# A change to a kernel

A Trainium2 kernel in raw Bass. Each change is traced through the code before it is run; then its result is given, and at the end why.

## The inputs

From the reference program:

~~~python
D_MODEL = 1024
BATCH = 1
SEQ = 256
DEPTH = 4
CTX_LEN = 256
GRID_W = 64
N_MIXERS = 3
EPS = 1e-6
NA_HEADS = 16
NA_HEAD_DIM = D_MODEL // NA_HEADS
NA_KH = 8
NA_KW = 16
NA_SCALE = NA_HEAD_DIM ** -0.5
RET_HEADS = 4
RET_QK_DIM = D_MODEL // RET_HEADS
RET_V_DIM = 2 * D_MODEL // RET_HEADS
RET_CHUNK = 128
ROPE_BASE = 10000.0
CONV_WIDTH = 31
FFN_HIDDEN = 2816
FFN_CONV_WIDTH = 3
N_NA_LAYERS = (DEPTH + 2) // 3
N_RET_LAYERS = (DEPTH + 1) // 3
N_CONV_LAYERS = DEPTH // 3
kernel_name = 'hybrid_na_retnet_conformer_dit'
F32 = jnp.float32
_drawn_inputs = setup_inputs
def setup_inputs(seed: int = 0) -> dict:
    key = jax.random.key(seed)
    ks = iter(jax.random.split(key, 48))
    D = D_MODEL
    def nrm(shape, scale):
        return jax.random.normal(next(ks), shape, F32) * scale
    base_logit = jnp.log(jnp.power(2.0, 5.0 + jnp.arange(RET_HEADS, dtype=F32)) - 1.0)
    return {
        'x': nrm((BATCH, SEQ, D), 1.0),
        'c': nrm((BATCH, D), 1.0),
        'ctx': nrm((BATCH, CTX_LEN, D), 1.0),
        'c_ctx': nrm((D,), 1.0),
        'ada_w': nrm((DEPTH, D, 6 * D), D ** -0.5),
        'ada_b': nrm((DEPTH, 6 * D), 0.02),
        'norm_mix': 1.0 + nrm((DEPTH, D), 0.1),
        'norm_ffn': 1.0 + nrm((DEPTH, D), 0.1),
        'na_w_qkv': nrm((N_NA_LAYERS, D, 3 * D), D ** -0.5),
        'na_w_o': nrm((N_NA_LAYERS, D, D), D ** -0.5),
        'na_q_gain': 1.0 + nrm((N_NA_LAYERS, NA_HEAD_DIM), 0.1),
        'na_k_gain': 1.0 + nrm((N_NA_LAYERS, NA_HEAD_DIM), 0.1),
        'na_rpb': nrm((N_NA_LAYERS, NA_HEADS, 2 * NA_KH - 1, 2 * NA_KW - 1), 0.1),
        'ret_w_q': nrm((N_RET_LAYERS, D, RET_HEADS * RET_QK_DIM), D ** -0.5),
        'ret_w_k': nrm((N_RET_LAYERS, D, RET_HEADS * RET_QK_DIM), D ** -0.5),
        'ret_w_v': nrm((N_RET_LAYERS, D, RET_HEADS * RET_V_DIM), D ** -0.5),
        'ret_w_g': nrm((N_RET_LAYERS, D, RET_HEADS * RET_V_DIM), D ** -0.5),
        'ret_w_o': nrm((N_RET_LAYERS, RET_HEADS * RET_V_DIM, D), (RET_HEADS * RET_V_DIM) ** -0.5),
        'ret_gn_gain': 1.0 + nrm((N_RET_LAYERS, RET_HEADS * RET_V_DIM), 0.1),
        'ret_decay_logit': base_logit + nrm((N_RET_LAYERS, 2, RET_HEADS), 0.1),
        'cv_w_pw1': nrm((N_CONV_LAYERS, D, 2 * D), D ** -0.5),
        'cv_b_pw1': nrm((N_CONV_LAYERS, 2 * D), 0.02),
        'cv_w_dw': nrm((N_CONV_LAYERS, CONV_WIDTH, D), CONV_WIDTH ** -0.5),
        'cv_b_dw': nrm((N_CONV_LAYERS, D), 0.02),
        'cv_ln_g': 1.0 + nrm((N_CONV_LAYERS, D), 0.1),
        'cv_ln_b': nrm((N_CONV_LAYERS, D), 0.02),
        'cv_w_pw2': nrm((N_CONV_LAYERS, D, D), D ** -0.5),
        'cv_b_pw2': nrm((N_CONV_LAYERS, D), 0.02),
        'ffn_w_up': nrm((DEPTH, D, 2 * FFN_HIDDEN), D ** -0.5),
        'ffn_w_dw': nrm((DEPTH, FFN_CONV_WIDTH, FFN_HIDDEN), FFN_CONV_WIDTH ** -0.5),
        'ffn_b_dw': nrm((DEPTH, FFN_HIDDEN), 0.02),
        'ffn_w_down': nrm((DEPTH, FFN_HIDDEN, D), FFN_HIDDEN ** -0.5),
    }
def setup_inputs(seed=0):
    import zlib
    import numpy as np
    out = dict(_drawn_inputs(seed))
    spreads = {}
    factors = {'na_q_gain': 4.091,
     'na_k_gain': 4.361,
     'na_rpb': 8.0,
     'cv_b_pw1': 8.0,
     'cv_b_dw': 8.0,
     'cv_ln_b': 8.0,
     'cv_b_pw2': 6.909,
     'ffn_b_dw': 3.375}
    for name, (base, spread) in spreads.items():
        noise = np.random.default_rng([zlib.crc32(name.encode()), seed]).standard_normal(out[name].shape)
        drawn = base * np.exp(spread * noise) if base else spread * noise
        out[name] = __import__('jax').numpy.asarray(drawn.astype(out[name].dtype))
    for name, factor in factors.items():
        out[name] = (out[name] * factor).astype(out[name].dtype)
    return out
~~~

## The kernel

This version passes the check below. Parts that the changes do not touch are left out, as marked.

~~~python
from contextlib import ExitStack
import numpy as np
import concourse.bass as bass
from concourse import mybir
F32 = mybir.dt.float32
F32R = mybir.dt.float32r
ALU = mybir.AluOpType
ACT = mybir.ActivationFunctionType
AX = mybir.AxisListType.X
P = 128
D = 1024
C = D // P
CTX = 256
SEQ = 256
T = CTX + SEQ
TB = T // P
# ... lines 17 to 19 left out
ALL = slice(0, T)
CT = slice(0, CTX)
XT = slice(CTX, T)
NA_HEADS = 16
NA_HD = D // NA_HEADS
# ... lines 25 to 41 left out
FC = FFN_H // P
DOWN = (8, 8, 6)
SLOTS = 4
# ... lines 45 to 50 left out
ADA_QK = 4
# ... lines 52 to 55 left out
IN_V = 4
OUT_SPLITS = ((17, 19, 21), (13, 14, 15))
IN_HEADS = 0
IN_O = (0, 1, 3, 4)
# ... lines 60 to 65 stand in the diff
        self.first, self.per, self.i = first, per, i
        self.slot = first % SLOTS
        self.n = first + per * i
        self.lap = first // SLOTS + (per // SLOTS) * i
    def ahead(self, k):
        return Step(self.first + k, self.per, self.i)
def plan():
    group, tile, ready, cond = 0, 0, 0, 0
    layers = []
    for layer in range(DEPTH):
        p = {"mix": group, "mix_tile": tile, "mix_ready": ready}
        ready += 2 * C
        if layer % 3 == 0:
            p["v"] = group + 16
            p["o"] = p["v"] + 8
            p["o_ready"] = ready
            ready += C if layer == DEPTH - 1 else 2 * C
            group, tile = p["o"] + 8, tile + 32
        elif layer % 3 == 1:
            p["v"] = group + 16
            p["g"] = p["v"] + 16
            p["o"] = p["g"] + 16
            group, tile = p["o"] + 16, tile + 56
        else:
            p["o"] = group + 2 * C
            p["o_ready"] = ready
            ready += C
            group, tile = p["o"] + 8, tile + 24
# ... lines 94 to 101 left out
        p["up"] = group
# ... lines 103 to 105 left out
        group, tile = p["down"] + C * len(DOWN), tile + 2 * FC + C
        p["end"] = group
        layers.append(p)
    return layers, group
class Heads:
    def __init__(self, layer):
        self.last = layer == DEPTH - 1
        self.blocks = (2, 3) if self.last else (0, 1, 2, 3)
        self.units = [(i, par, b) for i in range(C) for b in self.blocks for par in range(2)]
        self.n = len(self.units)
# ... lines 116 to 122 stand in the diff
    def group(self, n):
# ... lines 124 to 134 stand in the diff
        return sum(b < 2 for _, _, b in self.units[:n + 1])
def bodies(engine, count, unroll=False):
    if unroll:
        yield from range(count)
# ... lines 139 to 146 left out
def build(nc, x, ada, weights, ada_in, ada_bias, gain, na_gain, rpb, na_mask, rope, decay, dist, gn_gain,
# ... lines 148 to 150 left out
    with ctx:
# ... lines 152 to 155 left out
        X = sb("X", [P, C, T])
# ... lines 157 to 191 left out
        peak = sb("peak", [P, 4])
# ... lines 193 to 213 left out
        Ohi, Olo = Out[:, 0:C, :], Out[:, C:2 * C, :]
        QK, V, rel_flat, wide_pT = region(
# ... lines 216 to 236 left out
        prob = ring + [root[:, :], total[:, :]]
# ... lines 238 to 243 left out
        bank = [ctx.enter_context(nc.psum_tensor(f"bank{b}", [P, 512], F32)) for b in range(8)]
# ... lines 245 to 247 left out
        v_made = sem("v_made")
# ... lines 249 to 263 left out
        tile_free = sem("tile_free")
# ... lines 265 to 288 left out
        h_ready = sem("h_ready")
# ... lines 290 to 358 left out
        FREE0 = 4
# ... lines 360 to 404 left out
        def _(sp):
# ... lines 406 to 426 left out
            for layer, p in enumerate(layers):
# ... lines 428 to 431 left out
                done = SLOTS * (ADA_QK - 1) if layer == 0 else 0
# ... lines 433 to 440 left out
        def _(pool):
# ... lines 442 to 464 left out
            def pairs_staged(layer):
# ... lines 466 to 470 left out
                for half in range(2):
                    if half:
                        pool.wait_ge(rel_ready, 2 * j + 1)
                    for par in range(2):
                        for a in range(6):
# ... lines 476 to 478 left out
                            g.dma_start(dst[64 * par:64 * par + 64, :, a, :], src).then_inc(rel_loaded, 16)
# ... lines 480 to 506 left out
            for layer, p in enumerate(layers):
# ... lines 508 to 510 left out
                    out_tile = p["mix_tile"] + 24
                elif layer % 3 == 1:
                    def add(dst, a0, b0):
                        return g.tensor_tensor(dst, decay_t[:, 0, a0:a0 + CTX], decay_t[:, 1, b0:b0 + CTX], ALU.add)
                    for h in range(RET_HEADS):
# ... lines 516 to 521 left out
                        for b, (left, right) in enumerate((((P, 3 * P), (3 * P, P)), ((0, 2 * P), (2 * P, 0)),
# ... lines 523 to 525 left out
                            add(A[h % 2][b][:, CT], *left).then_inc(mask_made, 1)
                            add(A[h % 2][b][:, XT], *right).then_inc(mask_made, 1)
                    pool.wait_ge(ret_out, 3 * RET_HEADS)
                    out_tile = p["mix_tile"] + 48
                else:
                    pool.wait_ge(norm_summed, upto(r, XT))
                    for t in (U, Uhi, Ulo):
                        g.memset(t[:, :, :, 0:CONV_PAD].bitcast(F32), 0.0).then_inc(pads_cleared, 1)
                        g.memset(t[:, :, :, CTX + CONV_PAD:].bitcast(F32), 0.0).then_inc(pads_cleared, 1)
# ... lines 535 to 550 left out
                    out_tile = p["mix_tile"] + 16
# ... lines 552 to 559 left out
        def _(pe):
# ... lines 561 to 568 left out
            def three_moving(dst, st, w, hi, lo, start, stop):
                t.matmul(dst, hi, Whi[:, st.slot, w], start=start, stop=False)
                t.matmul(dst, lo, Whi[:, st.slot, w], start=False, stop=False)
                return t.matmul(dst, hi, Wlo[:, st.slot, w], start=False, stop=stop)
            def tile(index, static, groups, hi, lo, tok, ready=None):
                pe.wait_ge(tile_free, index + 1)
# ... lines 575 to 584 left out
            def two_tiles(index, steps, tok, ready):
                pe.wait_ge(tile_free, index + 2)
                pe.wait_ge(lo_split, steps[1].n + 1)
                for k in range(C):
                    pe.wait_ge(h_ready, ready + k + 1)
# ... lines 590 to 594 left out
            def three_tiles(index, steps, ready, r):
# ... lines 596 to 600 left out
                pe.wait_ge(tile_free, index + 2)
                pe.wait_ge(lo_split, steps[1].n + 1)
                for k in range(C):
                    pe.wait_ge(h_ready, ready + k + 1)
# ... lines 605 to 611 left out
                pe.wait_ge(tile_free, index + 3)
                pe.wait_ge(lo_split, steps[2].n + 1)
                third(CT)
                for k in range(C):
                    pe.wait_ge(h_ready, ready + C + k + 1)
# ... lines 617 to 622 left out
            def last_halves(index, tiles, groups, hi, lo, r):
                for m in tiles:
                    pe.wait_ge(tile_free, index + m + 1)
# ... lines 626 to 633 left out
                done = 0
                for m in tiles:
                    k = 0
                    for st, n in groups[m]:
                        for q in range(n):
# ... lines 639 to 644 left out
                            k, done = k + 1, done + 1
# ... lines 646 to 660 left out
            def norm_sum(r, tok):
                pe.wait_ge(sum_step, sum_first(r + 1) - (2 if tok == CT and HALVED[r] == 2 else 0))
# ... lines 663 to 671 left out
            def first_norm_sum():
                for n, (done, c) in enumerate(((first_added, 3), (first_added_too, 7))):
                    pe.wait_ge(done, 3)
# ... lines 675 to 688 left out
            def first_tile(step, m, chunks):
                pe.wait_ge(lo_split, step.n + 1)
                for k in chunks:
                    pe.wait_ge(h_ready, 2 * k + 2)
# ... lines 693 to 696 left out
            def first_tiles(p, steps):
                pe.wait_ge(tile_free, p["mix_tile"] + 4)
# ... lines 699 to 717 left out
            def tokens_major(first, count, tile0):
                for i, peeled_off in peeled(pe, count // 2):
                    for y in range(2):
                        for b in range(TB):
                            if not peeled_off:
                                pe.wait_ge(tile_free, tile0 + b + 1 + TB * (y - 1) + 2 * TB * i)
                            elif V_BANKS[y][b] < 4:
                                pe.wait_ge(tile_free, tile0 + V_BANKS[y][b] + 1)
                        for quarter in range(4):
                            st = Step(first + 4 * y + quarter, 8, i)
                            pe.wait_ge(lo_split, st.n + 1)
                            for q in range(2):
                                k = 2 * quarter + q
                                for b in range(TB):
                                    tk = slice(P * b, P * b + P)
                                    last = three_moving(bank[V_BANKS[y][b]][:, :], st, slice(512 * q, 512 * q + 512),
                                                        Hhi[:, k, tk], Hlo[:, k, tk], k == 0, k == C - 1)
# ... lines 735 to 742 stand in the diff
                    for q in range(2):
# ... lines 744 to 750 stand in the diff
                j = layer // 3
                last_layer = layer == DEPTH - 1
                qk0 = 2 * C * j
                def head_sum(k_static, k, tok):
# ... lines 755 to 757 left out
                for nth, tok in ((0, ALL), (1, XT if last_layer else ALL)):
                    for i, first in ((0, True), (1, False)) if layer == 0 else peeled(pe, 2):
# ... lines 760 to 770 left out
                        elif together:
                            three_tiles(p["mix_tile"], steps[:3], p["mix_ready"], 2 * layer)
                        for m in range(4 if together and layer == 0 else 0, 4):
                            k = 8 * nth + m + 4 * i
                            if not (together and m < 3):
                                tile(p["mix_tile"] + k, m, [(steps[m], C)], Hhi, Hlo, tok)
# ... lines 777 to 784 left out
                    pe.wait_ge(mod_ready, 4 * ADA_FIRST)
                values_early(p["v"], p["mix_tile"] + 16)
                h = Heads(layer)
                v0 = (TB + 2) * j
# ... lines 789 to 794 stand in the diff
                        pe.wait_ge(v_made, v0 + 2 + b)
                    tk = slice(P * b, P * b + P)
                    last = three_moving(bank[7][:, :], st, slice(512 * (k % 2), 512 * (k % 2) + 512),
                                        Hhi[:, k, tk], Hlo[:, k, tk], k == 0, k == C - 1)
# ... lines 799 to 802 left out
                def scores(n):
                    i, par, b = h.units[n]
                    keys = CT if b < 2 else ALL
# ... lines 806 to 812 stand in the diff
                        pe.wait_ge(narrow_copied, h.narrow(n))
                    else:
                        pe.wait_ge(wide_copied, h.wide(n))
                def turn(n):
                    i, par, b = h.units[n]
# ... lines 818 to 823 left out
                    for kb in range(2 if b < 2 else TB):
                        last = t.transpose(bank[4 + n % 2][:, P * kb:P * kb + P], prob[n % 6][:, P * kb:P * kb + P],
                                           ident[:, :])
                    last.then_inc(p_turned, 1)
                def attend(n):
# ... lines 829 to 849 stand in the diff
                    items = h.items(s)
                    for n in items[:1]:
                        late_values(n)
# ... lines 853 to 857 left out
                    if 2 * s - 7 in h.ends:
                        attend(2 * s - 7)
                tok = XT if last_layer else ALL
                pe.wait_ge(h_ready, p["o_ready"] + (C if last_layer else 2 * C))
                groups = [[(Step(p["o"] + m), C)] for m in range(C)]
                for m in range(C if last_layer else C - 2):
                    tile(p["mix_tile"] + 24 + m, m, groups[m], Ohi, Olo, tok)
                if not last_layer:
                    last_halves(p["mix_tile"] + 28, (2, 3), groups[4:], Ohi, Olo, 1)
            def retention(p):
                for i, first in peeled(pe, 4):
                    if first:
                        three_tiles(p["mix_tile"], [Step(p["mix"] + m) for m in range(3)], p["mix_ready"], 2)
                    for m in range(3 if first else 0, 4):
                        tile(p["mix_tile"] + m + 4 * i, m, [(Step(p["mix"] + m, 4, i), C)], Hhi, Hlo, ALL)
                tokens_major(p["v"], 4, p["mix_tile"] + 16)
                pe.wait_ge(rope_step, 17)
                def scores(h):
                    for kb in range(TB):
                        if h and kb < 3:
                            pe.wait_ge(weighted, 3 * (h - 1) + kb + 1)
                        elif h == 0 and kb in (0, 2):
                            pe.wait_ge(tile_free, FREE0 + p["mix_tile"] + (28 if kb == 0 else 29))
                        dst = bank[kb][:, :] if kb < 2 else bank[2][:, CTX * (kb - 2):CTX * (kb - 1)]
# ... lines 882 to 886 left out
                def mix_values(h):
                    for kb in range(TB):
                        pe.wait_ge(score_lo, 3 * h + min(kb, 2) + 1)
                        for b in range(0 if kb < 2 else 2, TB):
                            if h and kb == 0:
                                pe.wait_ge(gn_done, TB * (h - 1) + b + 1)
                            if h == 0 and kb == 0 and b == 0:
                                pe.wait_ge(tile_free, FREE0 + p["mix_tile"] + 32)
# ... lines 895 to 910 left out
                            tile(p["mix_tile"] + 32 + m, m, [(Step(p["g"] + m), C)], Hhi, Hlo, ALL)
                    mix_values(h)
                tile(p["mix_tile"] + 34, 2, [(Step(p["g"] + 2), C)], Hhi, Hlo, ALL)
# ... lines 914 to 922 left out
                        tile(p["mix_tile"] + 32 + m + 4 * i, m, [(Step(p["g"] + m, 4, i), C)], Hhi, Hlo, ALL)
                groups = [[(Step(p["o"] + 2 * m), 8), (Step(p["o"] + 2 * m + 1), 8)] for m in range(C)]
                for m in range(C - 1):
                    tile(p["mix_tile"] + 48 + m, m, groups[m], Yhi, Ylo, ALL,
                         (tile_free, FREE0 + p["mix_tile"] + 32) if m == 0 else None)
                last_halves(p["mix_tile"] + 52, (3,), groups[4:], Yhi, Ylo, 3)
            def conv(p):
# ... lines 930 to 932 left out
                        three_tiles(p["mix_tile"], steps + [steps[1].ahead(1)], p["mix_ready"], 4)
                    else:
                        for m in range(1 if c == 1 else 0, 2):
                            tile(p["mix_tile"] + 2 * c + m, 2 * c + m, [(steps[m], C)], Hhi, Hlo, ALL)
# ... lines 937 to 976 left out
                for n, (done, count, part) in enumerate(((ln_added, 3, total), (ln_added_too, 2, root),
                                                         (ln_square, C, LN_SQUARES[C - 1]))):
                    pe.wait_ge(done, count)
# ... lines 980 to 990 left out
                        two_tiles(p["mix_tile"] + 16, [Step(p["o"] + m) for m in range(2)], ALL, p["o_ready"])
                    for m in range(2 if first else 0, 4 if first else 2):
                        tile(p["mix_tile"] + 16 + m + 4 * i, m, groups[m if first else 4 + m], Hhi, Hlo, ALL)
                last_halves(p["mix_tile"] + 20, (2, 3), groups[4:], Hhi, Hlo, 5)
# ... lines 995 to 1044 left out
        def _(act):
            a = nc.scalar
            def split_group(st):
                act.wait_ge(raw_loaded[st.slot], 16 * (st.lap + 1))
                a.activation(Whi[:, st.slot, :], raw[:, st.slot, :], ACT.Copy).then_inc(hi_split, 1)
# ... lines 1050 to 1056 left out
            def sum_products(n, per=0, i=0):
# ... lines 1058 to 1060 left out
                a.activation(w, w, ACT.Copy, accum_out=cond_sum[:, n % COND_SLOTS, 0:1]).then_inc(cond_summed, 1)
# ... lines 1062 to 1068 left out
            def square_last(r, tok):
                if tok == CT:
                    act.wait_ge(ctx_added, ctx_first(r + 1))
                else:
                    act.wait_ge(tile_free, FREE0 + residual_end(r))
                a.activation(last_square[:, tok], X[:, C - 1, tok], ACT.Square).then_inc(last_squared, streams(tok))
            def root_of_norm(r, tok):
                act.wait_ge(norm_summed, upto(r, tok))
                cols = slice(2 * token_blocks(tok)[0], 2 * token_blocks(tok)[-1] + 2)
                a.activation(token_root[:, cols], bank[4][:, cols], ACT.Sqrt, bias=eps[:, :], scale=1.0 / D)\
                    .then_inc(norm_root, streams(tok))
            def high(r, half, first, end):
                k0 = 2 * C * r + (C * half if r < 2 * DEPTH - 1 else 0)
                hs = XT if half else CT
                for c in range(first, end):
                    act.wait_ge(norm_scaled, k0 + c + 1)
                    a.activation(Hhi[:, c, hs], ring[c % 4][:, hs], ACT.Identity,
                                 bias=mod[:, r // 2 % 2, 3 * C * (r % 2) + c, half:half + 1]).then_inc(h_hi, 1)
            def norm_apply(r, following):
# ... lines 1088 to 1094 left out
                square_last(r, CT)
                root_of_norm(r, CT)
# ... lines 1097 to 1105 left out
            def na(layer, p):
# ... lines 1107 to 1109 left out
                def root_of(k_static, k, tok):
                    act.wait_ge(qk_summed, qk0 + k + 1)
                    a.activation(na_root[:, k_static % 4, tok], bank[4 + k_static % 2][:, tok], ACT.Sqrt,
                                 bias=eps[:, :], scale=1.0 / NA_HD).then_inc(qk_root, 1)
# ... lines 1114 to 1120 stand in the diff
                    else:
                        act.wait_ge(v_block, (TB - 1) * j + b + 1)
                    a.activation(V[:, b, 512:1024], bank[7][:, :], ACT.Copy).then_inc(v_made, 1)
                if layer:
# ... lines 1125 to 1136 left out
                        root_of(3, 8 * nth + 3 + 4 * i, tok)
                if layer == 0:
                    act.wait_ge(ada_used, ADA_QK)
                    for n in range(COND_SLOTS):
# ... lines 1141 to 1151 stand in the diff
                    reload(3, p["cond_end"])
                h = Heads(layer)
                def copy_turned(n):
                    i, par, b = h.units[n]
# ... lines 1156 to 1159 left out
                    a.activation(wide_pT[:, h.parity(i), par, :, P * (b - 2):P * (b - 1)],
                                 bank[4 + n % 2][:, :].rearrange("p (k q) -> p k q", q=P), ACT.Copy)\
                        .then_inc(wide_copied, 1)
                def exponentials(n):
                    i, par, b = h.units[n]
                    keys = CT if b < 2 else ALL
# ... lines 1166 to 1177 stand in the diff
                        evict_late(h.block_after(s))
                    for n in (2 * s, 2 * s + 1):
                        if n < h.n:
                            exponentials(n)
                        if 0 <= n - 6 < h.n and h.units[n - 6][2] >= 2:
                            copy_turned(n - 6)
                    if 2 * s - 9 in h.ends:
# ... lines 1185 to 1193 left out
            def retention(p):
# ... lines 1195 to 1198 left out
                a.activation(small[:, 1, :], small[:, 0, :], ACT.Exp, scale=-1.0).then_inc(lg_step, 1)
                act.wait_ge(lg_step, 3)
                a.activation(small[:, 2, :], small[:, 1, :], ACT.Ln, bias=1.0).then_inc(lg_step, 1)
# ... lines 1202 to 1204 left out
                for i in bodies(act, 2):
                    for y in range(2):
                        for quarter in range(4):
                            split(Step(p["v"] + 4 * y + quarter, 8, i))
                        act.wait_ge(weights_used, Step(p["v"] + 4 * y + 3, 8, i).n + 1)
                        for b in range(TB):
                            a.activation(Vhi[:, b, bass.ts(2 * i + y, 512)], bank[V_BANKS[y][b]][:, :], ACT.Copy)\
                                .then_inc(ret_v_hi, 1)
                act.wait_ge(lg_step, 6)
                def decays(h):
                    act.wait_ge(dist_loaded, 16 * (h + 1))
                    for way in range(2):
                        lg = log_gamma[:, RET_HEADS * way + h:RET_HEADS * way + h + 1]
                        a.activation(decay_t[:, way, :], decay_t[:, way, :], ACT.Exp, scale=lg).then_inc(decayed, 1)
                def high_scores(h):
                    act.wait_ge(ret_scored, 3 * h + 3)
                    for b in range(3):
                        act.wait_ge(weighted, 3 * h + b + 1)
                        a.activation(Ahi[h][b], A[h % 2][b], ACT.Copy).then_inc(score_hi, 1)
                decays(0)
                high_scores(0)
                for h in range(RET_HEADS):
# ... lines 1227 to 1233 left out
                    a.activation(sd4[:, :], mv[:, :, 1], ACT.Sqrt, bias=eps[:, :]).then_inc(gn_root, 1)
                    if h == 2:
                        split(Step(p["g"]))
                for c in range(RET_VC):
                    act.wait_ge(gn_turned, c + 1)
                    a.activation(OT[:, c, :], bank[4 + c % 4][:, :], ACT.Copy).then_inc(ot_copied, 1)
                a.preload_act_table(ACT.Silu)
                for i, first in peeled(act, 4):
                    for m in range(4):
# ... lines 1243 to 1248 left out
                        a.activation(Yhi[:, m + 4 * i, :], ring[m], ACT.Copy).then_inc(y_hi, 1)
# ... lines 1250 to 1252 left out
            def conv(p):
# ... lines 1254 to 1264 left out
                a.activation(w_hi[:, :, :], cvf[:, :, pe_first:pe_first + PE_TAPS], ACT.Copy).then_inc(filter_split, 1)
                act.wait_ge(filter_split, 2)
                for c in range(C):
# ... lines 1268 to 1270 left out
                    a.activation(glu_s[:, k, :], bank[2 * k + 1][:, :], ACT.Sigmoid,
                                 bias=cvb[:, 1, c:c + 1]).then_inc(glu_sigmoid, 1)
                    if c == 0:
                        split(steps[0])
                    act.wait_ge(tile_free, FREE0 + p["mix_tile"] + 2 * c + 1)
# ... lines 1276 to 1279 left out
                    a.activation(Uhi[:, k, :, CONV_PAD:CONV_PAD + CTX], U[:, k, :, CONV_PAD:CONV_PAD + CTX],
                                 ACT.Copy).then_inc(u_hi, 1)
# ... lines 1282 to 1313 left out
                for c in range(C):
# ... lines 1315 to 1318 left out
                    a.activation(Hhi[:, c, :], hb[:, c % 2, :], ACT.Copy).then_inc(h_hi, 1)
# ... lines 1320 to 1322 left out
            def ffn(layer, p):
# ... lines 1324 to 1329 left out
                for i in bodies(act, FC // 2):
                    for m in range(4):
                        split(Step(p["up"] + m, 4, i))
                        k = m // 2
                        act.wait_ge(tile_free, FREE0 + p["up_tile"] + m + 1 + 4 * i)
                        if m % 2 == 0:
                            a.activation(cv[:, k, tok], cv[:, k, tok], ACT.Gelu_apprx_tanh).then_inc(gelu_done, 1)
                        else:
                            a.activation(Ghi[:, k + 2 * i, tok], cv[:, k, tok], ACT.Copy).then_inc(g_hi, 1)
# ... lines 1339 to 1369 left out
            for c in range(C):
                for half, hs in halves(ALL):
                    act.wait_ge(norm_scaled, 2 * c + half + 1)
                    a.activation(Hhi[:, c, hs], ring[(2 * c + half) % 4][:, hs], ACT.Identity,
                                 bias=mod[:, 0, c, half:half + 1]).then_inc(h_hi, 1)
# ... lines 1375 to 1388 left out
        def _(dve):
# ... lines 1390 to 1429 left out
            def ada_store(index, piece=None):
# ... lines 1431 to 1433 left out
                v.tensor_reduce(ada_sum[:, :, :], strips, axis=AX, op=ALU.add).then_inc(strips_added, 1)
# ... lines 1435 to 1456 left out
            def normed_chunks(r, half, first, end):
                layer, part = r // 2, r % 2
                hs = XT if half else CT
                ready = layers[layer]["ffn_ready" if part else "mix_ready"]
                ready += C * half if r < 2 * DEPTH - 1 else 0
                def low(c):
                    dve.wait_ge(h_hi, ready + c + 1)
                    v.scalar_tensor_tensor(Hlo[:, c, hs], ring[c % 4][:, hs],
                                           mod[:, layer % 2, 3 * C * part + c, half:half + 1],
                                           Hhi[:, c, hs].bitcast(F32), ALU.add, ALU.subtract).then_inc(h_ready, 1)
                if first == 0:
                    dve.wait_ge(norm_rstd, upto(r, XT if half else CT))
                for c in range(first, end):
                    if c >= 4:
                        dve.wait_ge(h_ready, ready + c - 3)
                    v.scalar_tensor_tensor(ring[c % 4][:, hs], X[:, c, hs], scale[:, part, c, half:half + 1],
                                           spread_bank(r, hs)[:, hs], ALU.mult, ALU.mult).then_inc(norm_scaled, 1)
# ... lines 1474 to 1485 left out
            def first_scale(half, done):
                at = slice(4 * half, 4 * half + 4)
                dve.wait_ge(mod_ready, 8 * (half + 1))
                v.scalar_tensor_tensor(scale[:, 0, at, :], mod[:, 0, C + 4 * half:C + 4 * half + 4, :], 1.0,
                                       gains[:, 0, 0, at].unsqueeze(2).to_broadcast([P, 4, 2]),
                                       ALU.add, ALU.mult).then_inc(done, 1)
                dve.wait_ge(done, 1)
            def first_chunks(first, end, splits):
                def low(n):
                    c, half = divmod(n, 2)
                    hs = XT if half else CT
                    dve.wait_ge(h_hi, n + 1)
                    v.scalar_tensor_tensor(Hlo[:, c, hs], ring[n % 4][:, hs], mod[:, 0, c, half:half + 1],
                                           Hhi[:, c, hs].bitcast(F32), ALU.add, ALU.subtract).then_inc(h_ready, 1)
                for c in range(first, end):
                    for half, hs in halves(ALL):
                        n = 2 * c + half
                        if n >= 4:
                            dve.wait_ge(h_ready, n - 3)
                        v.scalar_tensor_tensor(ring[n % 4][:, hs], X[:, c, hs], scale[:, 0, c, half:half + 1],
                                               spread_bank(0, ALL)[:, hs], ALU.mult, ALU.mult).then_inc(norm_scaled, 1)
# ... lines 1507 to 1511 left out
            def norm_halves(r, tiles, add_half, following):
# ... lines 1513 to 1526 left out
                add_half(tiles[-1], bank[6], 1, XT, tile_free)
# ... lines 1528 to 1532 left out
            def add_half(layer, part):
                def add(m, src, half, hs, done):
                    v.scalar_tensor_tensor(X[:, m, hs], src[:, hs], mod[:, layer % 2, C * (3 * part + 2) + m, half:half + 1],
                                           X[:, m, hs], ALU.mult, ALU.add).then_inc(done, 1)
                return add
            def residual(layer, part, src, m, tok):
                for half, hs in halves(tok):
                    gate = mod[:, layer % 2, bass.ds(C * (3 * part + 2) + m, 1), half]
                    last = v.scalar_tensor_tensor(X[:, m, hs], src[:, hs], gate, X[:, m, hs], ALU.mult, ALU.add)
                last.then_inc(tile_free, 1)
            def projected(layer, part, first, stride, tok, hosted, end=0):
# ... lines 1544 to 1558 left out
                    cond_flush(end)
                if whole < C:
                    for q in range(stride * (C - whole) - 2):
                        split(Step(first + stride * whole + q))
# ... lines 1563 to 1577 stand in the diff
                last_layer = layer == DEPTH - 1
                qk0 = 2 * C * j
                for nth, tok in ((0, ALL), (1, XT if last_layer else ALL)):
                    part = 1 - nth
                    def normed(m, k, i, tok):
# ... lines 1583 to 1585 left out
                        v.scalar_tensor_tensor(QK[:, C * part + m + 4 * i, tok], bank[m][:, tok],
                                               qk_gain[:, j, part:part + 1],
                                               na_root[:, m, tok], ALU.mult, ALU.mult).then_inc(tile_free, 1)
# ... lines 1589 to 1602 left out
                v.memset(rel_flat[:, 0:CTX], 0.0).then_inc(biased, 1)
# ... lines 1604 to 1606 left out
                def peaks(n):
                    i, par, b = h.units[n]
                    keys = CT if b < 2 else ALL
                    dve.wait_ge(scored, h.u0 + n + 1)
                    if b >= 2:
# ... lines 1612 to 1622 stand in the diff
                    if s >= 4 and h.units[2 * s - 8][2] < 2:
                        dve.wait_ge(narrow_scaled, h.narrow(2 * s - 7))
                    v.reciprocal(rinv[:, s % 4, :], psum_p[:, s % 4, :]).then_inc(inverted, 1)
                def scale_wide(s):
                    if h.units[2 * s][2] >= 2:
                        dve.wait_ge(inverted, h.u0 // 2 + s + 1)
                        for par in range(2):
                            p = prob[(2 * s + par) % 6]
                            v.tensor_scalar(p, p, rinv[:, s % 4, par:par + 1], None, ALU.mult).then_inc(wide_scaled, 1)
                def copy_turned(n):
                    i, par, b = h.units[n]
                    dve.wait_ge(p_turned, h.u0 + n + 1)
                    if n >= 8:
                        dve.wait_ge(attended, n // 4 - 1)
                    v.tensor_copy(narrow_pT[:, par, :, P * b:P * b + P],
                                  bank[4 + n % 2][:, CT].rearrange("p (k q) -> p k q", q=P)).then_inc(narrow_copied, 1)
                def out_low(n):
# ... lines 1640 to 1646 stand in the diff
                    if 2 * s < h.n:
                        peaks(2 * s)
                    if 2 * s < h.n:
                        peaks(2 * s + 1)
# ... lines 1651 to 1657 left out
                    if 2 * s - 9 in h.ends:
# ... lines 1659 to 1661 left out
                dve.wait_ge(v_made, v0 + 2 + TB)
                dve.sem_inc(tile_free, TB)
# ... lines 1664 to 1666 left out
            def retention(p):
# ... lines 1668 to 1677 left out
                for i in bodies(dve, 4):
                    for k in range(2):
# ... lines 1680 to 1687 left out
                        v.tensor_copy(QKr[:, j, CT], first[:, CT]).then_inc(tile_free, 1)
                        v.tensor_tensor(rope_t[:, 2, :], second[:, XT], sin, ALU.mult)
                        v.tensor_tensor(rope_t[:, 3, :], second[:, XT], cos, ALU.mult)
                        v.tensor_copy(QKr[:, j + 1, CT], second[:, CT]).then_inc(tile_free, 1)
                        dve.wait_ge(tile_free, FREE0 + p["mix_tile"] + 2 * k + 2 + 4 * i)
# ... lines 1693 to 1697 left out
                for i in bodies(dve, 2):
                    for y in range(2):
                        for quarter in range(4):
                            split(Step(p["v"] + 4 * y + quarter, 8, i))
                        for b in range(TB):
                            dve.wait_ge(ret_v_hi, TB * y + b + 1 + 2 * TB * i)
                            at = bass.ts(2 * i + y, 512)
                            v.tensor_tensor(Vlo[:, b, at], bank[V_BANKS[y][b]][:, :], Vhi[:, b, at].bitcast(F32),
                                            ALU.subtract).then_inc(tile_free, 1)
# ... lines 1707 to 1736 left out
                for i, first in peeled(dve, 4):
                    for m in range(4):
# ... lines 1739 to 1745 left out
                        v.tensor_tensor(Ylo[:, m + 4 * i, :], ring[m], Yhi[:, m + 4 * i, :].bitcast(F32),
                                        ALU.subtract).then_inc(tile_free, 1)
                projected(1, 0, p["o"], 2, ALL, lambda m: ())
            def conv(p):
# ... lines 1750 to 1765 left out
                for c in range(C):
# ... lines 1767 to 1770 left out
                    v.scalar_tensor_tensor(U[:, k, :, inside], bank[2 * k][:, :].rearrange("p (s n) -> p s n", s=2),
                                           cvb[:, 0, c:c + 1], pair, ALU.add, ALU.mult).then_inc(tile_free, 1)
                    if c == 0:
                        split(steps[0])
                    dve.wait_ge(tile_free, FREE0 + p["mix_tile"] + 2 * c + 1)
                    dve.sem_inc(tile_free, 1)
                    done = (len(taps) + 1) * c
                    for n, tap in enumerate(taps):
                        w = cvf[:, c, tap:tap + 1]
                        acc = sums[n % 2]
                        if n < 2:
                            v.tensor_scalar(acc, U[:, k, :, tap:tap + CTX], w, None, ALU.mult).then_inc(tap_done, 1)
                        else:
                            dve.wait_ge(tap_done, done + n - 1)
# ... lines 1785 to 1795 left out
                    dve.wait_ge(tap_done, done + len(taps))
# ... lines 1797 to 1814 left out
                def low(c):
                    dve.wait_ge(h_hi, p["o_ready"] + c + 1)
                    v.tensor_tensor(Hlo[:, c, :], hb[:, c % 2, :], Hhi[:, c, :].bitcast(F32), ALU.subtract)\
                        .then_inc(h_ready, 1)
                for c in range(C):
                    if c >= 2:
                        dve.wait_ge(h_ready, p["o_ready"] + c - 1)
# ... lines 1822 to 1825 left out
                def biased_out(c, src, tok):
                    dve.wait_ge(tile_free, FREE0 + p["mix_tile"] + 16 + c - 1)
# ... lines 1828 to 1836 left out
                def add(c, src, half, hs, done):
                    if half == 0:
                        dve.wait_ge(tile_free, FREE0 + p["mix_tile"] + 16 + c - 1)
# ... lines 1840 to 1844 left out
            def ffn(layer, p):
# ... lines 1846 to 1848 left out
                for i, first in peeled(dve, FC // 2):
                    for m in range(4):
# ... lines 1851 to 1853 left out
                        if m % 2 == 0:
# ... lines 1855 to 1863 left out
                            v.scalar_tensor_tensor(c3[:, :, :-1], u3[:, :, 1:], f[:, 0, 2:3], c3[:, :, :-1],
                                                   ALU.mult, ALU.add).then_inc(tile_free, 1)
                            split(st)
                        else:
                            dve.wait_ge(gelu_done, FC * layer + k + 1 + 2 * i)
                            v.tensor_tensor(cv[:, k, tok], cv[:, k, tok], bank[m][:, tok], ALU.mult)\
                                .then_inc(tile_free, 1)
# ... lines 1871 to 1879 left out
            dve.sem_inc(tile_free, FREE0)
# ... lines 1881 to 1899 left out
            dve.wait_ge(h_ready, C)
# ... lines 1901 to 2000 left out
~~~

## The check

Each version is built for the chip and then run in the instruction-level simulator with its race detector on. The run must end, and the outputs must be finite and agree with the reference within bounds. A version can fail by a data race, a semaphore race, a deadlock, NaN or inf, wrong values, a read of memory that it has not written, or a refusal by the build. The simulator fills memory that was never written with NaN and refuses most reads of bytes that still belong to an earlier tile.

## Change 1, to the kernel above

~~~diff
--- before.py
+++ after.py
@@ -60,6 +60,7 @@
 IN_DOWN = ((0, 0, 1, 1) + tuple(range(2, 21)), tuple(g for g in range(20) if g % 4 != 3))
 HALVED = (0, 2, 1, 1, 1, 2, 1, 0)
 V_BANKS = (6, 7, 0, 1), (2, 3, 4, 5)
+EARLY_BANKS = (7, 6, 0, 1)
 FAR = 1e30
 class Step:
     def __init__(self, first, per=0, i=0):
@@ -116,7 +117,7 @@
         self.u0 = 8 * C if self.last else 0
         self.wide0 = 4 * C if self.last else 0
         per = 2 * len(self.blocks)
-        self.fill = (3, 3, 2) * TB if self.last else (3, 3, 2) + (2,) * 12
+        self.fill = (3, 3, 2) * TB if self.last else (0, 4) * 8
         self.filled = [sum(self.fill[:s]) for s in range(len(self.fill) + 1)]
         self.splits = OUT_SPLITS[self.last]
         self.ends = {n: (n // per, 0 if n % 8 == 3 and not self.last else 1) for n in range(3, self.n, 4)}
@@ -124,11 +125,16 @@
         return n // 4
     def parity(self, i):
         return i % 2 if self.last else 0
+    def out_bank(self, n):
+        i, stream = self.ends[n]
+        return 6 if i < C // 2 else 6 + (i % 2 if self.last else stream)
+    def out_free(self, n):
+        return max([m // 4 + 1 for m in self.ends if m < n and self.out_bank(m) == self.out_bank(n)], default=0)
     def items(self, s):
         return range(self.filled[s], self.filled[s + 1]) if s < len(self.fill) else range(0)
     def block_after(self, s):
         done = self.filled[s] if 0 < s < len(self.filled) else 0
-        return done // C - 1 if done and done % C == 0 else None
+        return done // C - 1 if done and done % C == 0 and self.fill[s - 1] else None
     def wide(self, n):
         return self.wide0 + sum(b >= 2 for _, _, b in self.units[:n + 1])
     def narrow(self, n):
@@ -735,8 +741,8 @@
                             last.then_inc(weights_used, 1)
             def values_early(first, tile0):
                 for b in range(TB):
-                    if V_BANKS[0][b] < 4:
-                        pe.wait_ge(tile_free, tile0 + V_BANKS[0][b] + 1)
+                    if EARLY_BANKS[b] < 4:
+                        pe.wait_ge(tile_free, tile0 + EARLY_BANKS[b] + 1)
                 for quarter in range(4):
                     st = Step(first + quarter)
                     pe.wait_ge(lo_split, st.n + 1)
@@ -744,7 +750,7 @@
                         k = 2 * quarter + q
                         for b in range(TB):
                             tk = slice(P * b, P * b + P)
-                            last = three_moving(bank[V_BANKS[0][b]][:, :], st, slice(512 * q, 512 * q + 512),
+                            last = three_moving(bank[EARLY_BANKS[b]][:, :], st, slice(512 * q, 512 * q + 512),
                                                 Hhi[:, k, tk], Hlo[:, k, tk], k == 0, k == C - 1)
                     last.then_inc(weights_used, 1)
             def na(layer, p):
@@ -789,6 +795,8 @@
                 def late_values(n):
                     b, k = divmod(n, C)
                     st = Step(p["v"] + 4 + k // 2)
+                    if n == 0:
+                        pe.wait_ge(tile_free, FREE0 + p["mix_tile"] + 2 * C + 1)
                     if b == 0:
                         pe.wait_ge(lo_split, st.n + 1)
                     elif k == 0:
@@ -806,7 +814,7 @@
                     half = slice(64 * par, 64 * par + 64)
                     if n >= 4:
                         pe.wait_ge(exped, h.u0 + n - 3)
-                    t.matmul(bank[n % 4][:, keys], QK[half, i, P * b:P * b + P], QK[half, 8 + i, keys],
+                    t.matmul(bank[(n + 2) % 4][:, keys], QK[half, i, P * b:P * b + P], QK[half, 8 + i, keys],
                              start=True, stop=True).then_inc(scored, 1)
                 def copies(n):
                     if h.units[n][2] < 2:
@@ -829,21 +837,21 @@
                     i, stream = h.ends[n]
                     copies(n - 1)
                     copies(n)
-                    if h.group(n) >= 1:
-                        pe.wait_ge(h_ready, p["o_ready"] + h.group(n))
+                    if h.out_free(n):
+                        pe.wait_ge(h_ready, p["o_ready"] + h.out_free(n))
                     if i >= C // 2:
                         pe.wait_ge(v_made, v0 + 2 + TB)
                     turned = wide_pT[:, h.parity(i), :, :, :] if stream else narrow_pT
                     n_keys = TB if stream else 2
                     for kb in range(n_keys):
                         for par in range(2):
-                            last = t.matmul(bank[6][64 * par:64 * par + 64, 0:CTX],
+                            last = t.matmul(bank[h.out_bank(n)][64 * par:64 * par + 64, 0:CTX],
                                             V[:, kb, NA_HD * (2 * i + par):NA_HD * (2 * i + par + 1)],
                                             turned[:, par, kb, :], start=kb == 0, stop=kb == n_keys - 1)
                     last.then_inc(attended, 1)
                 for s in range(h.n // 2 + 4):
-                    if s == 0:
-                        pe.wait_ge(tile_free, FREE0 + p["mix_tile"] + 2 * C + TB)
+                    if s < 2:
+                        pe.wait_ge(tile_free, FREE0 + p["mix_tile"] + 2 * C + TB * s)
                     for n in (2 * s, 2 * s + 1):
                         if n < h.n:
                             scores(n)
@@ -1114,7 +1122,7 @@
                 def evict_early():
                     act.wait_ge(weights_used, p["v"] + 4)
                     for b in range(2, TB):
-                        a.activation(V[:, b, 0:512], bank[V_BANKS[0][b]][:, :], ACT.Copy).then_inc(v_made, 1)
+                        a.activation(V[:, b, 0:512], bank[EARLY_BANKS[b]][:, :], ACT.Copy).then_inc(v_made, 1)
                 def evict_late(b):
                     if b == TB - 1:
                         act.wait_ge(weights_used, p["v"] + 8)
@@ -1141,11 +1149,12 @@
                         load_weights(n)
                 a.preload_act_table(ACT.Exp)
                 for q in range(4):
+                    if q == 3:
+                        evict_early()
                     split(Step(p["v"] + q))
                     if layer == 0 and q:
                         sum_products(q - 1)
                         reload(q - 1, p["cond_end"])
-                evict_early()
                 split(Step(p["v"] + 4))
                 if layer == 0:
                     sum_products(3)
@@ -1166,12 +1175,12 @@
                     act.wait_ge(peaked, h.u0 + n + 1)
                     if n >= 6:
                         act.wait_ge(p_turned, h.u0 + n - 5)
-                    a.activation(prob[n % 6][:, keys], bank[n % 4][:, keys], ACT.Exp, bias=peak[:, n % 4:n % 4 + 1],
+                    a.activation(prob[n % 6][:, keys], bank[(n + 2) % 4][:, keys], ACT.Exp, bias=peak[:, n % 4:n % 4 + 1],
                                  scale=1.0 if b < 2 else -1.0, accum_out=psum_p[:, n // 2 % 4, par:par + 1]).then_inc(exped, 1)
                 def out_high(n):
                     i, stream = h.ends[n]
                     act.wait_ge(attended, h.u0 // 4 + n // 4 + 1)
-                    a.activation(Ohi[:, i, XT if stream else CT], bank[6][:, 0:CTX], ACT.Copy)\
+                    a.activation(Ohi[:, i, XT if stream else CT], bank[h.out_bank(n)][:, 0:CTX], ACT.Copy)\
                         .then_inc(h_hi, 1)
                 for s in range(h.n // 2 + 5):
                     if h.block_after(s) is not None:
@@ -1563,15 +1572,18 @@
                     norm_halves(r, tuple(range(whole, C)), add_half(layer, part),
                                 [Step(first + stride * C - 2 + n) for n in range(2)])
             def values_early(first, hosts, made):
-                for quarter in range(4):
+                def step(quarter):
                     split(Step(first + quarter))
                     if hosts:
                         weigh(quarter, hb[:, :, :].rearrange("p k t -> p (k t)"), follows=quarter >= COND_SLOTS)
+                for quarter in range(3):
+                    step(quarter)
                 dve.wait_ge(weights_used, first + 4)
                 for b in range(2):
-                    v.tensor_copy(V[:, b, 0:512], bank[V_BANKS[0][b]][:, :]).then_inc(tile_free, 1)
+                    v.tensor_copy(V[:, b, 0:512], bank[EARLY_BANKS[b]][:, :]).then_inc(tile_free, 1)
                 dve.wait_ge(v_made, made + 2)
                 dve.sem_inc(tile_free, 2)
+                step(3)
                 split(Step(first + 4))
             def na(layer, p):
                 j = layer // 3
@@ -1612,11 +1624,11 @@
                         at = CTX + (2 * i + par) * 6 * GRID_W + (2 * GRID_W if b == 2 else 0)
                         bias = bass.AP(rel_flat[:, :].tensor, rel_flat[:, :].offset,
                                        [list(rel_flat[:, :].ap[0]), [at, 2], [1, CTX]])
-                        sx = bank[n % 4][:, :].rearrange("p (s k) -> p s k", s=2)
+                        sx = bank[(n + 2) % 4][:, :].rearrange("p (s k) -> p s k", s=2)
                         v.tensor_tensor_reduce(sx, sx, bias, -1.0, 3e38, ALU.add, ALU.min,
                                                accum_out=peak[:, n % 4:n % 4 + 1]).then_inc(peaked, 1)
                     else:
-                        v.tensor_reduce(peak[:, n % 4:n % 4 + 1], bank[n % 4][:, keys], axis=AX, op=ALU.max,
+                        v.tensor_reduce(peak[:, n % 4:n % 4 + 1], bank[(n + 2) % 4][:, keys], axis=AX, op=ALU.max,
                                         negate=True).then_inc(peaked, 1)
                 def invert_sums(s):
                     dve.wait_ge(exped, h.u0 + 2 * s + 2)
@@ -1640,7 +1652,7 @@
                     i, stream = h.ends[n]
                     hs = XT if stream else CT
                     dve.wait_ge(h_hi, p["o_ready"] + n // 4 + 1)
-                    v.tensor_tensor(Olo[:, i, hs], bank[6][:, 0:CTX], Ohi[:, i, hs].bitcast(F32),
+                    v.tensor_tensor(Olo[:, i, hs], bank[h.out_bank(n)][:, 0:CTX], Ohi[:, i, hs].bitcast(F32),
                                     ALU.subtract).then_inc(h_ready, 1)
                 dve.wait_ge(biased, j + 1)
                 for s in range(h.n // 2 + 5):
~~~

### Trace

1. The diff, hunk by hunk.
 - `EARLY_BANKS = (7, 6, 0, 1)` gives early value blocks 0 and 1 banks 7 and 6.
 - `Heads.fill` becomes `(0, 4) * 8` when not last; `out_bank` and `out_free` are new; `block_after` also tests `self.fill[s - 1]`.
 - PE `values_early` uses the new banks.
 - PE `late_values(0)` waits `tile_free` at `+ 2 * C + 1`; `scores` uses `bank[(n + 2) % 4]`.
 - `attend` uses `out_bank` and `out_free`; the loop wait on `tile_free` becomes `s < 2` with `TB * s`.
 - ACT: `evict_early` reads the new banks and moves before `split` of quarter 3; `exponentials` and `out_high` take the new banks.
 - DVE: `values_early` does three steps, the copies, `sem_inc`, then `step(3)`; `peaks` and `out_low` take the new banks.

2. Fill counts. `(0, 4) * 8` sums to 32 = TB * C, and `filled` runs 0, 0, 4, 4, 8, 8, ..., 32. `block_after` gives block 0 at s = 4 (done 8, `fill[3]` = 4) and None at s = 5 (`fill[4]` = 0). Blocks 1, 2 and 3 follow at s = 8, 12 and 16. Four evictions, once each. The last layer's `(3, 3, 2) * TB` has no zero, so the new test changes nothing there.

3. Can late values deadlock with evictions? Item 8 is at PE step 5 and waits `v_made` at `v0 + 2 + 1`. ACT evicts block 0 at its step 4, before `exponentials(8)`, and needs items 4..7, issued at PE step 3. PE step 3 scores units 6 and 7, which need `exped` for units 2 and 3, ACT step 1. The eviction leads its consumer by a step. The final block is issued at s = 15 and evicted at s = 16, while the first `attend` with i = 4 is n = 35 at s = 21. No cycle appears in the printed lines; the rest of the turn scheduling is left out.

4. Does moving `evict_early` before `split(Step(p["v"] + 3))` strand PE? `weights_used >= p["v"] + 4` requires group v + 3 to have been split. The body of `split` is left out. In `projected`, the last two groups of the projection go to `following` after their own tiles, and conv calls `split(steps[0])` after consuming a tile; both show that `split(st)` prepares a group ahead. Group v + 3 is then prepared by an earlier call, and DVE's three-step order is matched. DVE's `v_made` wait needs only ACT's eviction, which now precedes quarter 3's split. No circular wait follows.

5. PE `values_early` waits: blocks 2 and 3 use banks 0 and 1 and wait `tile0 + 1` and `tile0 + 2`, that is FREE0 + mix_tile + 13 and + 14. Tiles 12 and 13, the last in banks 0 and 1, are covered. Banks 6 and 7 only swap blocks; the same pair was written there before.

6. Score banks. Unit 0 takes bank 2, unit 1 bank 3, unit 2 bank 0, unit 3 bank 1. The wait at s = 0 is FREE0 + mix_tile + 16: all sixteen QK tiles normalised, freeing banks 2 and 3 and writing QK. At s = 1 it is + 20: all four early blocks evicted. Unit 4 reuses bank 2 after `exped` at 1. `peaks` and `exponentials` use the same index, so scores, maxima and exponentials agree.

7. Output banks. Not last: n = 3 and n = 7 use bank 6; n = 35 uses bank 6, n = 39 bank 7, n = 43 bank 6 with `out_free` = 35 // 4 + 1 = 9. `h_ready` at o_ready + 9 means `out_low(35)` finished. n = 39 finds no earlier user and waits zero, but `i >= C // 2` waits `v_made` at `v0 + 2 + TB`, after the final read of bank 7. In the last layer i = 5 takes bank 7 under the same wait. `out_high` and `out_low` read the same function. That part holds.

8. Bank 7 between early block 0 and late item 0. When not last, item 0 is at s = 1, behind the + 20 wait, so its + 17 wait is already met. In the last layer `fill[0]` is 3, so item 0 is issued at s = 0, where the loop waits only + 16. There the + 17 wait is the sole guard of bank 7.

9. Which increments can meet + 17? DVE runs `v.tensor_copy(V[:, b, 0:512], bank[EARLY_BANKS[b]][:, :]).then_inc(tile_free, 1)` for banks 7 and 6, then `dve.wait_ge(v_made, made + 2)` and `dve.sem_inc(tile_free, 2)`. The value starts at + 16. Copies first give 17, 18, then 20. If `sem_inc` fires first, the value goes from 16 to 18 and meets + 17 with the bank 7 copy unfinished.

10. Is `sem_inc` ordered after the copies? `v_made` at made + 2 comes from ACT evicting banks 0 and 1, which waits only `weights_used`, the same condition that releases the copies. It says nothing about DVE's copies. No wait on `tile_free` stands between copies and `sem_inc`. The Trainium skill's PSUM page states that a sequencer instruction waits only for prior instructions to be dispatched, so a separate increment can fire while the engine instruction is in flight. The old + 20 wait needed all four increments and was indifferent to their order; + 17 is not.

11. Could another line close it? In conv, `dve.wait_ge(tile_free, ...)` stands directly before `dve.sem_inc(tile_free, 1)`; it also serves the taps' read of U, so it proves no rule. `lo_split` for group v + 4 orders weight preparation, and no printed line ties it to the bank 7 copy. ACT takes two 512-column evictions and DVE two copies, so in usual timing the first copy finishes before `v_made` rises; the numbers would then come out right, but timing is not ordering.

12. `step(3)` moved after `sem_inc` hosts `weigh(3)` on `hb`; ACT reaches `sum_products(3)` after its split and before any exponential, so the pairing is kept. The body of `weigh` is left out.

13. Weighing. Banks, counts and values otherwise agree. The exposed place is the last layer's `late_values(0)`: a partial threshold on `tile_free` that either a copy or the bare `sem_inc` can satisfy, with a PSUM overwrite behind it. A semaphore race is forecast as the first report, ahead of the data race on bank 7. Doubt remains over whether the detector treats one engine's increments as ordered.

Verdict before the run: it fails with a semaphore race (chance of passing: 42 in 100).

### Result

The version failed with a semaphore race.

~~~text
SemaphoreRace: DVE (I-17511) increments semaphore 142:tile_free from 290 to 292 and is not ordered after PE (I-9626)'s wait for it >= 289, which can be met by DVE (I-17508) (incremented it to 289) and also by this update: on hardware the wait may pass after either.
~~~

## Trying a fix

Steps 9 and 10 found it: DVE's `sem_inc` (I-17511, 290 to 292) is not ordered after the bank 7 copy (I-17508, to 289), and either meets PE's 289. DVE must await both copies before `sem_inc`; the early +17 threshold then stays.

~~~diff
--- before.py
+++ after.py
@@ -1582,4 +1582,6 @@
                 for b in range(2):
                     v.tensor_copy(V[:, b, 0:512], bank[EARLY_BANKS[b]][:, :]).then_inc(tile_free, 1)
+                mix_tile = next(q["mix_tile"] for q in layers if q.get("v") == first)
+                dve.wait_ge(tile_free, FREE0 + mix_tile + 2 * C + 2)
                 dve.wait_ge(v_made, made + 2)
                 dve.sem_inc(tile_free, 2)
~~~

In the last layer the new wait asks for 4 + 268 + 18 = 290, which the two copies supply themselves, so it cannot deadlock. The bare increment then follows every increment that PE's 289 counts. The lookup assumes the left-out call passes `p["v"]`, which is likely because `first + 4` mirrors ACT's wait. A second fault in the new bank 7 outputs or turn scheduling could still appear; passing is more likely than not. Chance of passing: 77 in 100.

The patched version passed the check.

The run confirms that ordering `sem_inc` after both copies closes the race; the patched version was not run on a chip. It cures the fault: +17 and the early item 0 stay. The words "must await both copies" ask for more than the race detector's rule: PE's 289 counts only the bank 7 copy's increment, so a DVE wait for 289 would give the same order. It gives up only DVE's running on past unfinished copies to `sem_inc` and `step(3)`. The lookup of `mix_tile` rested on a left-out call; since `next` has no default, the build shows that `first` is the `v` of some layer, and the pass agrees with its being that layer's own.

## Why change 1 failed

By the race detector's rule, an increment that a wait does not count, but that can also meet it, is safe only if ordered after that wait or after the increments it counted. `v_made` gives neither order. Before change 1, + 20 at `s == 0` counted the `sem_inc` itself.

On a chip an early pass could let PE overwrite bank 7 during the copy; whether `lo_split` also prevents that depends on the left-out `split`.

The trace in hindsight. Steps 8 to 10 decided it: the + 17 threshold, the two kinds of increment, and `v_made` not covering DVE's copies. Their counts recount correctly from a `mix_tile` of 84 + 108 + 76 = 268. Step 8's "the sole guard of bank 7" is unproved: `late_values` also waits `lo_split`, as step 11 admits. Step 4 rests on a guess about the left-out `split`, and step 12 leaves `weigh` open. Step 11's "usual timing" is unsupported: if DVE reaches its copies after ACT's evictions, `v_made` is already up and does not hold `sem_inc` back. The result settles the doubt of step 13 for the bare `sem_inc`; the message does not name the second copy's increment. The data race on bank 7 that step 13 ranked second was not reported in either run, and the patched version still issues item 0 at `s == 0` behind + 17.

To carry over. When a wait is lowered from the total of a group of increments to a partial count, check that every increment it no longer counts is ordered after the wait or after the increments it still counts. Program order alone does not give a separate `sem_inc` that order behind an engine instruction's increment.
